# A change to a kernel

A Trainium2 kernel in Tile. Each change is traced through the code before it is run; then its result is given, and at the end why.

## The inputs

From the reference program:

~~~python
D_MODEL = 2048
BATCH = 1
SEQ = 256
DEPTH = 1
CTX_LEN = 256
GRID_W = 64
D_CONV = D_MODEL // 2
CONV_WIDTH = 31
CONV_PAD = (CONV_WIDTH - 1) // 2
D_HGRN = D_MODEL // 2
HGRN_HEAD_DIM = 128
HGRN_HEADS = D_HGRN // HGRN_HEAD_DIM
HGRN_CHUNK = 64
D_FF = 4 * D_MODEL
N_MOD = 6
EPS = 1e-6
D_IN = 5 * D_HGRN + 2 * D_CONV + 2 * D_MODEL
kernel_name = 'hybrid_conformer_hgrn2_diffusion_block'
_drawn_inputs = setup_inputs
def setup_inputs(seed: int = 0) -> dict:
    key = jax.random.key(seed)
    ks = jax.random.split(key, 24)
    f32 = jnp.float32
    def nrm(k, shape, scale):
        return jax.random.normal(k, shape, f32) * scale
    def gain(k, shape):
        return 1.0 + 0.05 * jax.random.normal(k, shape, f32)
    return {
        'x': nrm(ks[0], (BATCH, SEQ, D_MODEL), 1.0),
        'c': nrm(ks[1], (BATCH, D_MODEL), 1.0),
        'ctx': nrm(ks[2], (BATCH, CTX_LEN, D_MODEL), 1.0),
        'c_ctx': nrm(ks[3], (D_MODEL,), 1.0),
        'w_mod': nrm(ks[4], (DEPTH, D_MODEL, N_MOD * D_MODEL), 0.5 * D_MODEL ** -0.5),
        'b_mod': nrm(ks[5], (DEPTH, N_MOD * D_MODEL), 0.02),
        'norm_pre_mix': gain(ks[6], (DEPTH, D_MODEL)),
        'norm_post_mix': gain(ks[7], (DEPTH, D_MODEL)),
        'norm_pre_mlp': gain(ks[8], (DEPTH, D_MODEL)),
        'norm_post_mlp': gain(ks[9], (DEPTH, D_MODEL)),
        'w_in': nrm(ks[10], (DEPTH, D_MODEL, D_IN), D_MODEL ** -0.5),
        'conv_dw_w': nrm(ks[11], (DEPTH, CONV_WIDTH, D_CONV), CONV_WIDTH ** -0.5),
        'conv_dw_b': nrm(ks[12], (DEPTH, D_CONV), 0.02),
        'conv_ln_g': gain(ks[13], (DEPTH, D_CONV)),
        'conv_ln_b': nrm(ks[14], (DEPTH, D_CONV), 0.02),
        'conv_pw_w': nrm(ks[15], (DEPTH, D_CONV, D_MODEL), D_CONV ** -0.5),
        'hgrn_lb_logits': nrm(ks[16], (2, DEPTH + 1, D_HGRN), 0.5),
        'hgrn_norm_g': gain(ks[17], (DEPTH, D_HGRN)),
        'hgrn_out_w': nrm(ks[18], (DEPTH, D_HGRN, D_MODEL), D_HGRN ** -0.5),
        'w_out': nrm(ks[19], (DEPTH, D_MODEL, D_MODEL), D_MODEL ** -0.5),
        'mlp_w1': nrm(ks[20], (DEPTH, D_MODEL, D_FF), D_MODEL ** -0.5),
        'mlp_w2': nrm(ks[21], (DEPTH, D_FF, D_MODEL), D_FF ** -0.5),
    }
def setup_inputs(seed=0):
    import zlib
    import numpy as np
    out = dict(_drawn_inputs(seed))
    spreads = {}
    factors = {'ctx': 5.557,
     'c_ctx': 6.981,
     'norm_pre_mix': 3.022,
     'norm_post_mix': 3.584,
     'norm_pre_mlp': 3.554,
     'norm_post_mlp': 3.82,
     'conv_dw_b': 20.792,
     'conv_ln_g': 23.655,
     'conv_ln_b': 61.48,
     'hgrn_lb_logits': 6.371,
     'hgrn_norm_g': 5.442}
    for name, (base, spread) in spreads.items():
        noise = np.random.default_rng([zlib.crc32(name.encode()), seed]).standard_normal(out[name].shape)
        drawn = base * np.exp(spread * noise) if base else spread * noise
        out[name] = __import__('jax').numpy.asarray(drawn.astype(out[name].dtype))
    for name, factor in factors.items():
        out[name] = (out[name] * factor).astype(out[name].dtype)
    return out
~~~

## The kernel

This version passes the check below.

~~~python
import collections
from contextlib import ExitStack
import numpy as np
import concourse.bass as bass
import concourse.tile as tile
from concourse import mybir
F32 = mybir.dt.float32
F32R = mybir.dt.float32r
I32 = mybir.dt.int32
U8 = mybir.dt.uint8
AF = mybir.ActivationFunctionType
ALU = mybir.AluOpType
P = 128
T = 256
D = 2048
KT = D // P
DH = 1024
NH = 8
CW = 31
PAD = 15
GW = 64
ROWS = T // GW
EPS = 1e-6
TW = 1024
PAGE = 1032
NPAGE = 29
AHEAD = 3
PB = 4
LIVE = 3
_PACK = [("c", 16), ("cc", 16), ("bmod", 96), ("g_pm", 16), ("g_qm", 16), ("g_pl", 16), ("g_ql", 16),
         ("dww", 8 * CW), ("dwb", 8), ("lng", 8), ("lnb", 8), ("lbl", 32), ("hng", 8), ("ident", 128), ("sel", 2)]
_OFF = {}
_o = 0
for _n, _w in _PACK:
    _OFF[_n] = (_o, _w)
    _o += _w
NPACK = _o
LEVELS = (1, 2, 4, 8, 16, 32, 64)
class Stream:
    def __init__(self, kn):
        self.kn = kn
        self.items = []
        self.done = 0
        self.ready = collections.deque()
    def add(self, ap, paged=False):
        self.items.append((ap, None, paged))
    def add_gemv(self, ap, fn):
        self.items.append((ap, fn, False))
    def prepare(self):
        ap, fn, paged = self.items[self.done]
        self.done += 1
        kn = self.kn
        nc = kn.nc
        raw = kn.wp.tile([P, TW], F32, name="raw", tag="raw", bufs=5)
        nc.sync.dma_start(raw, ap)
        if fn is not None:
            fn(raw)
            return
        if paged:
            hi, lo = (kn.page(F32R, "wpage")[:, :TW] for i in range(2))
        else:
            hi = kn.wp.tile([P, TW], F32R, name="whi", tag="whi", bufs=AHEAD)
            lo = kn.wp.tile([P, TW], F32R, name="wlo", tag="wlo", bufs=AHEAD)
        nc.scalar.activation(out=hi, in_=raw, func=AF.Copy)
        kn.los.append(nc.vector.tensor_tensor(lo, raw, hi.bitcast(F32), op=ALU.subtract))
        self.ready.append((hi, lo))
    def next(self):
        while len(self.ready) < AHEAD and self.done < len(self.items):
            self.prepare()
        while self.done < len(self.items) and self.items[self.done][1] is not None:
            self.prepare()
        return self.ready.popleft()
class Kernel:
    def __init__(self, ctx, tc, a, out):
        self.tc = tc
        self.nc = tc.nc
        self.a = a
        self.out = out
        self.wp = ctx.enter_context(tc.tile_pool(name="wp", bufs=1))
        self.pg = ctx.enter_context(tc.tile_pool(name="pg", bufs=1))
        self.sp = ctx.enter_context(tc.tile_pool(name="sp", bufs=1))
        self.cp = ctx.enter_context(tc.tile_pool(name="cp", bufs=1))
        self.ps = ctx.enter_context(tc.tile_pool(name="ps", bufs=1, space=bass.MemoryType.PSUM))
        self.bg = collections.deque()
        self.los = []
        self.credit = 0.0
    def push(self, gen):
        self.bg.append(gen)
        return gen
    def pump(self, us):
        self.credit = max(self.credit, min(self.credit + us, 6.0))
        for gen in list(self.bg)[:LIVE]:
            while self.credit > 0:
                try:
                    if True:
                        with self.tc.issue_after(self.los[-1 - 1].ins):
                            cost = next(gen)
                    else:
                        cost = next(gen)
                except StopIteration:
                    self.bg.remove(gen)
                    break
                if cost is None:
                    break
                self.credit -= cost
    def finish(self, gen):
        while gen in self.bg:
            self.credit = 100.0
            self.pump(0.0)
        self.credit = 0.0
    def page(self, dt, name):
        return self.pg.tile([P, PAGE], dt, name=name, tag="page", bufs=NPAGE)
    def bank(self):
        return self.ps.tile([P, 512], F32, name="bank", tag="bank", bufs=8)
    def small(self, n, name):
        if n <= T:
            return self.sp.tile([P, T], F32, name=name, tag="t1", bufs=8)[:, :n]
        if n <= 512:
            return self.sp.tile([P, 512], F32, name=name, tag="t2", bufs=8)[:, :n]
        return self.page(F32, name)[:, :n]
    def at(self, pages, b, n=1):
        return pages[b // PB][:, (b % PB) * T:(b % PB + n) * T]
    def pages(self, n, dt, name):
        return [self.page(dt, f"{name}{j}") for j in range(n)]
    def split(self, src, hi, lo):
        self.nc.scalar.activation(out=hi, in_=src, func=AF.Copy)
        self.nc.vector.tensor_tensor(lo, src, hi.bitcast(F32), op=ALU.subtract)
    def mm3(self, out, w, x, first, last):
        nc = self.nc
        nc.tensor.matmul(out, w[0], x[0], start=first, stop=False)
        nc.tensor.matmul(out, w[0], x[1], start=False, stop=False)
        nc.tensor.matmul(out, w[1], x[0], start=False, stop=last)
    def mm3r(self, out, x, w, first, last):
        nc = self.nc
        nc.tensor.matmul(out, x[0], w[0], start=first, stop=False)
        nc.tensor.matmul(out, x[0], w[1], start=False, stop=False)
        nc.tensor.matmul(out, x[1], w[0], start=False, stop=last)
    def blocks(self, n, x, nk, evac, us, group=2, first=0):
        for b0 in range(first, first + n, group):
            acc = self.bank()
            for j in range(group):
                o = acc[:, j * T:(j + 1) * T]
                for h in range(nk // 8):
                    hi, lo = self.stream.next()
                    for k8 in range(8):
                        k = 8 * h + k8
                        s = slice(k8 * P, (k8 + 1) * P)
                        self.mm3(o, (hi[:, s], lo[:, s]), x(k), k == 0, k == nk - 1)
                    if h < nk // 8 - 1 or j < group - 1:
                        self.pump(us)
            evac(b0, acc)
            self.pump(us)
    def rows(self, x, nk, evac, us):
        accs = [self.bank() for _ in range(4)]
        for k in range(nk):
            hi, lo = self.stream.next()
            for b in range(8):
                s = slice(b * P, (b + 1) * P)
                self.mm3(accs[b // 2][:, (b % 2) * T:(b % 2 + 1) * T], (hi[:, s], lo[:, s]), x(k), k == 0 and b % 2 == 0, k == nk - 1 and b % 2 == 1)
            if k < nk - 1:
                self.pump(us)
        for j in range(4):
            evac(2 * j, accs[j])
        self.pump(us)
    def tokens(self, x, evac, us):
        nc = self.nc
        for g in range(2):
            accs = [self.bank() for _ in range(4)]
            for k in range(KT):
                hi, lo = self.stream.next()
                xh, xl = x(k)
                for tb in range(2):
                    ts_ = slice(tb * P, (tb + 1) * P)
                    for j in range(2):
                        self.mm3r(accs[2 * tb + j], (xh[:, ts_], xl[:, ts_]), (hi[:, j * 512:(j + 1) * 512], lo[:, j * 512:(j + 1) * 512]), k == 0, k == KT - 1)
                if k < KT - 1:
                    self.pump(us)
            for tb in range(2):
                for j in range(2):
                    evac(tb, 2 * g + j, accs[2 * tb + j])
            self.pump(us)
    def cut(self, pages, tb, c):
        return pages[2 * tb + c // 2][:, (c % 2) * 512:(c % 2 + 1) * 512]
    def squares(self, out, src):
        junk = self.small(512, "junk")
        self.nc.scalar.activation(out=junk, in_=src, func=AF.Square, accum_out=out)
    def rstd_tok(self, parts):
        r = self.cp.tile([P, 2], F32, name="rtok", tag="rtok", bufs=4)
        self.nc.vector.tensor_reduce(r, parts.rearrange("p (t n) -> p t n", t=2), axis=mybir.AxisListType.X, op=ALU.add)
        self.rstd(r, r, 1.0 / D)
        return r
    def spread(self, cols, pages):
        nc = self.nc
        for j in range(4):
            ps = self.bank()
            for i in range(4):
                dg = self.small(P, "diag")
                nc.vector.tensor_scalar(out=dg, in0=self.v["ident"], scalar1=cols[:, 4 * j + i:4 * j + i + 1], scalar2=None, op0=ALU.mult)
                nc.tensor.matmul(ps[:, i * P:(i + 1) * P], self.ones, dg, start=True, stop=True)
            nc.scalar.copy(out=pages[j // 2][:, (j % 2) * 512:(j % 2 + 1) * 512], in_=ps)
            yield 1.4
    def rstd(self, ms, out, scale):
        nc = self.nc
        nc.scalar.activation(out=out, in_=ms, func=AF.Sqrt, scale=scale, bias=self.eps)
        nc.vector.reciprocal(out=out, in_=out)
    def run(self):
        nc, a = self.nc, self.a
        pack = self.cp.tile([P, NPACK], F32, name="pack")
        nc.sync.dma_start(pack, a["pack"])
        self.v = {n: pack[:, o:o + w] for n, (o, w) in _OFF.items()}
        v = self.v
        self.ones = self.cp.tile([P, P], F32, name="ones")
        nc.vector.memset(self.ones, 1.0)
        self.mean = self.cp.tile([P, P], F32, name="mean")
        nc.vector.memset(self.mean, 1.0 / DH)
        self.eps = self.cp.tile([P, 1], F32, name="eps")
        nc.vector.memset(self.eps, EPS)
        self.vp = []
        self.modv = self.cp.tile([P, 6 * KT], F32, name="modv")
        cc = pack[:, 0:32]
        sc = self.cp.tile([P, 32], F32, name="silu_c")
        nc.scalar.activation(out=sc, in_=cc, func=AF.Sigmoid)
        nc.vector.tensor_tensor(sc, sc, cc, op=ALU.mult)
        self.sc = sc
        s4 = self.cp.tile([P, KT * 4], F32R, name="s4")
        s4v = s4.rearrange("p (k f) -> p f k", f=4)
        for i in range(2):
            self.split(sc[:, i * 16:(i + 1) * 16], s4v[:, 2 * i, :], s4v[:, 2 * i + 1, :])
        lbl = v["lbl"].rearrange("p (d l h) -> p d l h", d=2, l=2)
        self.lb = self.cp.tile([P, 16], F32, name="lb")
        self.lbm = self.cp.tile([P, 16], F32, name="lbm")
        mx = self.cp.tile([P, 16], F32, name="lb_mx")
        e2 = self.cp.tile([P, 32], F32, name="lb_e")
        e2v = e2.rearrange("p (l d h) -> p l d h", l=2, d=2)
        mxv = mx.rearrange("p (d h) -> p d h", d=2)
        nc.vector.tensor_tensor(mxv, lbl[:, :, 0, :], lbl[:, :, 1, :], op=ALU.max)
        for l in range(2):
            nc.vector.tensor_tensor(e2v[:, l], lbl[:, :, l, :], mxv, op=ALU.subtract)
        nc.scalar.activation(out=e2, in_=e2, func=AF.Exp)
        nc.vector.tensor_tensor(mx, e2[:, 0:16], e2[:, 16:32], op=ALU.add)
        nc.vector.reciprocal(out=mx, in_=mx)
        nc.vector.tensor_tensor(self.lb, e2[:, 0:16], mx, op=ALU.mult)
        nc.vector.tensor_scalar(out=self.lbm, in0=self.lb, scalar1=-1.0, scalar2=1.0, op0=ALU.mult, op1=ALU.add)
        st = self.stream = Stream(self)
        steps = []
        n = 0
        for c in range(4):
            for which in (1, 0):
                for kq in range(8):
                    steps.append((c, which, kq))
                    st.add(a["wm0"][(4 * which + c) * 8 + kq])
                    if kq % 4 == 3 and (c, which, kq) >= (1, 0, 0) and (c, -which, kq) >= (1, -1, 7):
                        steps.append(None)
                        if n % 2 == 0:
                            st.add(a["wi0"][n // 2], paged=True)
                        n += 1
        for j in range((n + 1) // 2, 8):
            st.add(a["wi0"][j])
        gem = [(i, k, h) for i in range(4) for h in range(2) for k in range(KT)]
        gq = collections.deque(gem)
        def gemv(n):
            for _ in range(n):
                if gq:
                    i, k, h = gq.popleft()
                    st.add_gemv(a["wm1"][(i * KT + k) * 2 + h], lambda raw, i=i, k=k, h=h: self.gemv(raw, i, k, h))
        def w_in(b):
            for h in range(2):
                st.add(a["wi1"][2 * b + h])
        for j in range(8, 16):
            st.add(a["wi0"][j])
            gemv(1)
        for b in range(16, 24):
            w_in(b)
            gemv(1)
        for h in range(8):
            w_in(h)
            gemv(2)
            w_in(8 + h)
            gemv(2)
        for b in [*range(40, 48), *range(32, 40), *range(24, 32), *range(48, 80)]:
            w_in(b)
            if b % 7 < 2:
                gemv(1)
        for nm in ("who", "wpw"):
            for b in range(16):
                st.add(a[nm][b])
                if b % 2 == 0:
                    gemv(1)
        for b in range(32):
            st.add(a["wo"][b])
            if b % 2 == 0 and len(gq) > 2 * KT:
                gemv(1)
        assert len(gq) == 2 * KT
        def w1(q):
            for b in range(32):
                st.add(a["w1"][q * 32 + b])
                if b % 6 == 5:
                    gemv(1)
        def w2(q):
            for b in range(32):
                st.add(a["w2"][q * 32 + b])
                if b % 6 == 5:
                    gemv(1)
        for q in range(4):
            w1(q)
            w2(q)
        assert not gq
        bc = lambda r, n: r.rearrange("p (o t) -> p o t", o=1).broadcast_to([P, n, T])
        xt = [self.pages(4, F32, "x") for i in range(2)]
        hh, hl = ([self.pages(4, F32R, "h") for i in range(2)] for j in range(2))
        r4 = self.cp.tile([P, 4], F32, name="r4")
        def norms():
            ssq = self.cp.tile([P, 8], F32, name="ssq0")
            junk = self.page(F32, "junk")[:, :TW]
            for n in range(9):
                if n < 8:
                    i, tb, h = n // 4, n // 2 % 2, n % 2
                    nc.sync.dma_start(xt[i][2 * tb + h][:, :TW], a[("x", "ctx")[i]][tb * P:(tb + 1) * P, h * TW:(h + 1) * TW])
                if n:
                    nc.scalar.activation(out=junk, in_=xt[(n - 1) // 4][(n - 1) % 4][:, :TW], func=AF.Square, accum_out=ssq[:, n - 1:n])
                yield
            nc.vector.tensor_reduce(r4, ssq.rearrange("p (t n) -> p t n", n=2), axis=mybir.AxisListType.X, op=ALU.add)
            self.rstd(r4, r4, 1.0 / D)
            yield
        def hx(i):
            return lambda k: (self.at(hh[i], k), self.at(hl[i], k))
        A = self.cp.tile([P, 2 * KT], F32, name="A")
        Av = A.rearrange("p (i k) -> p i k", i=2)
        B = self.cp.tile([P, 2 * KT], F32, name="B")
        Bv = B.rearrange("p (i k) -> p i k", i=2)
        values = self.values(0, hx)
        turn = self.turn(xt, r4, [Av[:, 0], Av[:, 1]], [Bv[:, 0], Bv[:, 1]], hh, hl)
        def modulate(ch, which, ps):
            row = self.small(512, "row")[0:4, :]
            nc.scalar.copy(out=row, in_=ps[0:4, :])
            yield
            pt = self.bank()
            for j in range(4):
                nc.tensor.matmul(pt[:, 2 * j:2 * j + 2], row[:, j * P:(j + 1) * P], v["sel"][0:4, :], start=True, stop=True)
            dst = Av if which else Bv
            ks = slice(4 * ch, 4 * ch + 4)
            bm = v["bmod"][:, which * KT + 4 * ch:which * KT + 4 * ch + 4]
            for i in range(2):
                nc.vector.tensor_tensor(dst[:, i, ks], pt[:, 0:8].rearrange("p (j i) -> p i j", i=2)[:, i], bm, op=ALU.add)
                if which:
                    nc.vector.scalar_tensor_tensor(dst[:, i, ks], dst[:, i, ks], 1.0, v["g_pm"][:, ks], op0=ALU.add, op1=ALU.mult)
            if not which:
                yield
                next(turn)
                yield
                next(turn)
        late = iter(())
        normed = norms()
        for step in steps:
            if step is None:
                next(values)
                continue
            ch, which, kq = step
            if kq == 0:
                ps = self.bank()
            if ch == 0:
                next(normed, None)
            if kq in (1, 3, 5):
                next(late, None)
            hi, lo = st.next()
            for k2 in range(2):
                k = 2 * kq + k2
                s = slice(k2 * 512, (k2 + 1) * 512)
                w = s4[:, 4 * k:4 * k + 4]
                nc.tensor.matmul(ps[0:4, :], w, hi[:, s], start=(k == 0), stop=False)
                nc.tensor.matmul(ps[0:4, :], w, lo[:, s], start=False, stop=(k == KT - 1))
            if kq == 7:
                late = modulate(ch, which, ps)
                next(late)
        next(values)
        for _ in late:
            pass
        masks = self.cp.tile([P, 7 * P], U8, name="masks")
        mi = self.page(I32, "masks_in")[:, :7 * P]
        nc.gpsimd.dma_start(mi, a["masks"])
        nc.vector.tensor_copy(masks, mi)
        self.masks = masks.rearrange("p (l t) -> p l t", l=7)
        hlat = hx(0)
        for _ in values:
            pass
        for _ in self.values(1, hx):
            pass
        self.qp = self.pages(2, F32, "q")
        def ev_q(b, acc):
            sg = self.small(512, "sg")
            nc.scalar.activation(out=sg, in_=acc, func=AF.Sigmoid)
            nc.vector.scalar_tensor_tensor(self.at(self.qp, b, 2), acc, P ** -0.5, sg, op0=ALU.mult, op1=ALU.mult)
        self.blocks(8, hlat, KT, ev_q, 1.2)
        self.on = []
        self.ended = 0
        heads = []
        for h in range(NH):
            aL, aC = self.bank(), self.bank()
            for d in range(2):
                for hf in range(2):
                    hi, lo = st.next()
                    for i, o in ((1, aC), (0, aL)):
                        for k8 in range(8):
                            k = 8 * hf + k8
                            s = slice(k8 * P, (k8 + 1) * P)
                            self.mm3(o[:, d * T:(d + 1) * T], (hi[:, s], lo[:, s]), hx(i)(k), k == 0, k == KT - 1)
                        if (d, hf, i) != (1, 1, 0):
                            self.pump(1.95)
            e = self.page(F32, "fg")
            nc.scalar.activation(out=e[:, T:3 * T], in_=aL, func=AF.Sigmoid)
            nc.scalar.activation(out=e[:, :TW].rearrange("p (i t) -> p i t", t=T)[:, 0::3, :], in_=aC.rearrange("p (d t) -> p d t", d=2), func=AF.Sigmoid)
            heads.append(self.push(self.head(h, e, self.vp[h // 4])))
            if h > 2:
                self.finish(heads[h - 3])
            self.pump(1.95)
        cgp = self.pages(2, F32, "cg")
        def ev_cg(b, acc):
            nc.scalar.activation(out=self.at(cgp, b, 2), in_=acc, func=AF.Sigmoid)
        self.blocks(8, hlat, KT, ev_cg, 1.1)
        uh = self.pages(2, F32, "uh")
        uv = self.page(F32, "uv")
        RW = GW + 2 * PAD
        uhv = []
        for u in uh:
            nc.gpsimd.memset(u[:, :2 * ROWS * RW], 0.0)
            uhv += [u[:, j * ROWS * RW:(j + 1) * ROWS * RW].rearrange("p (r w) -> p r w", r=ROWS) for j in range(2)]
        uvv = uv[:, :4 * T].rearrange("p (b t) -> p b t", b=4)
        def ev_cv(b, acc):
            sg = self.at(cgp, b, 2)
            if b < 4:
                for j in range(2):
                    nc.vector.tensor_tensor(uhv[b + j][:, :, PAD:PAD + GW], acc[:, j * T:(j + 1) * T].rearrange("p (r w) -> p r w", r=ROWS),
                                            sg[:, j * T:(j + 1) * T].rearrange("p (r w) -> p r w", r=ROWS), op=ALU.mult)
            else:
                nc.vector.tensor_tensor(uvv[:, b - 4:b - 2, :], acc.rearrange("p (b t) -> p b t", b=2), sg.rearrange("p (b t) -> p b t", b=2), op=ALU.mult)
        self.blocks(8, hlat, KT, ev_cv, 1.1)
        conv = self.push(self.conv(uhv, uvv))
        self.sg = self.pages(2, F32, "silu_g")
        def ev_g(b, acc):
            sg = self.small(512, "sg")
            nc.scalar.activation(out=sg, in_=acc, func=AF.Sigmoid)
            for j in range(2):
                s = slice(j * T, (j + 1) * T)
                nc.vector.scalar_tensor_tensor(self.at(self.sg, b + j), acc[:, s], v["hng"][:, b + j:b + j + 1], sg[:, s], op0=ALU.mult, op1=ALU.mult)
        self.blocks(8, hlat, KT, ev_g, 1.1)
        for j in range(2):
            heads.append(self.push(self.readout(j)))
        gp = [[], []]
        def ev_gate(i):
            def ev(b, acc):
                if b % PB == 0:
                    gp[i].append(self.page(F32, "gate"))
                nc.scalar.activation(out=self.at(gp[i], b, 2), in_=acc, func=AF.Sigmoid)
            return ev
        self.blocks(16, hlat, KT, ev_gate(0), 1.1)
        self.blocks(16, hlat, KT, ev_gate(1), 1.1)
        for g in heads:
            self.finish(g)
        def ev_ho(b, acc):
            y = self.at(gp[1], b, 2)
            nc.vector.tensor_tensor(y, acc, y, op=ALU.mult)
        rx = lambda k: (self.at(self.rh, k), self.at(self.rl, k))
        self.blocks(16, rx, 8, ev_ho, 1.2)
        self.finish(conv)
        zh, zl = self.pages(4, F32R, "zh"), self.pages(4, F32R, "zl")
        def ev_pw(b, acc):
            z, y = self.at(gp[0], b, 2), self.at(gp[1], b, 2)
            nc.vector.tensor_tensor(z, acc, z, op=ALU.mult)
            nc.vector.tensor_tensor(z, z, y, op=ALU.add)
            self.split(z, self.at(zh, b, 2), self.at(zl, b, 2))
        cx = lambda k: (self.at(self.ch, k), self.at(self.cl, k))
        self.blocks(16, cx, 8, ev_pw, 1.2)
        xr = self.pages(4, F32, "xr")
        for j in range(4):
            nc.gpsimd.dma_start(xr[j][:, :TW], a["x"][(j // 2) * P:(j // 2 + 1) * P, (j % 2) * TW:(j % 2 + 1) * TW])
        yp = self.pages(4, F32, "y")
        mv = self.modv.rearrange("p (i k) -> p i k", k=KT)
        gain = self.cp.tile([P, KT], F32, name="gain")
        grow = self.pages(2, F32, "gain_row")
        ssq = self.cp.tile([P, 8], F32, name="ssq")
        def add_spread(i, g):
            nc.vector.tensor_tensor(gain, mv[:, i], v[g], op=ALU.mult)
            return self.push(self.spread(gain, grow))
        spread = add_spread(2, "g_qm")
        def ev_wo(tb, c, acc):
            self.finish(spread)
            self.squares(ssq[:, 4 * tb + c:4 * tb + c + 1], acc)
            nc.vector.tensor_tensor(self.cut(yp, tb, c), acc, grow[c // 2][:, (c % 2) * 512:(c % 2 + 1) * 512], op=ALU.mult)
        zx = lambda k: (self.at(zh, k), self.at(zl, k))
        self.tokens(zx, ev_wo, 1.4)
        A2 = self.cp.tile([P, KT], F32, name="A2")
        nc.vector.scalar_tensor_tensor(A2, mv[:, 4], 1.0, v["g_pl"], op0=ALU.add, op1=ALU.mult)
        r = self.rstd_tok(ssq)
        ssq2 = self.cp.tile([P, 8], F32, name="ssq2")
        for tb in range(2):
            for c in range(4):
                x1 = self.cut(xr, tb, c)
                nc.vector.scalar_tensor_tensor(x1, self.cut(yp, tb, c), r[:, tb:tb + 1], x1, op0=ALU.mult, op1=ALU.add)
                self.squares(ssq2[:, 4 * tb + c:4 * tb + c + 1], x1)
        r = self.rstd_tok(ssq2)
        h2h, h2l = self.pages(4, F32R, "h2h"), self.pages(4, F32R, "h2l")
        turn = self.turn([xr], r, [A2], [mv[:, 3]], [h2h], [h2l])
        next(turn)
        next(turn)
        def h2_first(k):
            if k % 2 == 0:
                next(turn, None)
            return h2x(k)
        h2x = lambda k: (self.at(h2h, k), self.at(h2l, k))
        y2 = self.pages(4, F32, "y2")
        hid = {}
        def up(q):
            uh_, ul_ = [], []
            hid[q] = (uh_, ul_)
            def ev(b, acc):
                if b % PB == 0:
                    uh_.append(self.page(F32R, "hidh"))
                    ul_.append(self.page(F32R, "hidl"))
                r = self.small(512, "relu")
                nc.scalar.activation(out=r, in_=acc, func=AF.Relu)
                sq = self.small(512, "rsq")
                nc.scalar.activation(out=sq, in_=r, func=AF.Square)
                self.split(sq, self.at(uh_, b, 2), self.at(ul_, b, 2))
            self.rows(h2x if q else h2_first, KT, ev, 1.4)
            self.blocks(8, h2x, KT, ev, 1.4, first=8)
        def down(q):
            uh_, ul_ = hid[q]
            def ev(tb, c, acc):
                y = self.cut(y2, tb, c)
                if q == 0:
                    nc.scalar.copy(out=y, in_=acc)
                elif q < 3:
                    nc.vector.tensor_tensor(y, acc, y, op=ALU.add)
                else:
                    self.finish(spread)
                    s = self.small(512, "ysum")
                    nc.vector.tensor_tensor(s, acc, y, op=ALU.add)
                    self.squares(ssq[:, 4 * tb + c:4 * tb + c + 1], s)
                    nc.vector.tensor_tensor(y, s, grow[c // 2][:, (c % 2) * 512:(c % 2 + 1) * 512], op=ALU.mult)
            self.tokens(lambda k: (self.at(uh_, k), self.at(ul_, k)), ev, 1.4)
        for q in range(3):
            up(q)
            down(q)
        up(3)
        spread = add_spread(5, "g_ql")
        down(3)
        r = self.rstd_tok(ssq)
        for tb in range(2):
            for c in range(4):
                x1 = self.cut(xr, tb, c)
                nc.vector.scalar_tensor_tensor(x1, self.cut(y2, tb, c), r[:, tb:tb + 1], x1, op0=ALU.mult, op1=ALU.add)
                nc.sync.dma_start(self.out[tb * P:(tb + 1) * P, c * 512:(c + 1) * 512], x1)
    def turn(self, xs, r, A, B, hh, hl):
        nc = self.nc
        dg = self.small(2 * P * len(xs), "diag")
        for j in range(2 * len(xs)):
            nc.vector.tensor_scalar(out=dg[:, j * P:(j + 1) * P], in0=self.v["ident"], scalar1=r[:, j:j + 1], scalar2=None, op0=ALU.mult)
        for k in range(0, KT, 2):
            for i, x in enumerate(xs):
                ps = self.bank()
                for j in range(2):
                    for tb in range(2):
                        o = (k + j) % 8 * P
                        nc.tensor.matmul(ps[:, j * T + tb * P:j * T + (tb + 1) * P], x[2 * tb + k // 8][:, o:o + P], dg[:, (2 * i + tb) * P:(2 * i + tb + 1) * P],
                                         start=True, stop=True)
                t = self.small(512, "turned")
                for j in range(2):
                    nc.scalar.activation(out=t[:, j * T:(j + 1) * T], in_=ps[:, j * T:(j + 1) * T], func=AF.Identity, scale=A[i][:, k + j:k + j + 1], bias=B[i][:, k + j:k + j + 1])
                self.split(t, self.at(hh[i], k, 2), self.at(hl[i], k, 2))
            yield
    def gemv(self, raw, i, k, h):
        nc = self.nc
        if k == 0:
            self.accv = self.page(F32, "gacc")
        acc = self.accv[:, :TW]
        s = self.sc[:, k:k + 1]
        if k == 0:
            nc.vector.tensor_scalar(out=acc, in0=raw, scalar1=s, scalar2=None, op0=ALU.mult)
        else:
            nc.vector.scalar_tensor_tensor(acc, raw, s, acc, op0=ALU.mult, op1=ALU.add)
        if k == KT - 1:
            self.bg.appendleft(self.gathered(acc, (2 + i) * KT + 8 * h))
    def gathered(self, acc, o):
        yield None
        nc = self.nc
        ps = self.bank()
        for j in range(8):
            nc.tensor.matmul(ps[:, j:j + 1], acc[:, j * P:(j + 1) * P], self.ones[:, 0:1], start=True, stop=True)
        nc.vector.tensor_tensor(self.modv[:, o:o + 8], ps[:, 0:8], self.v["bmod"][:, o:o + 8], op=ALU.add)
    def values(self, ch, hx):
        nc = self.nc
        accs = [self.bank() for _ in range(4)]
        for kq in range(8):
            hi, lo = self.stream.next()
            for k2 in range(2):
                k = 2 * kq + k2
                s = slice(k2 * 512, (k2 + 1) * 512)
                for i in range(2):
                    xh, xl = hx(i)(k)
                    for tb in range(2):
                        ts_ = slice(tb * P, (tb + 1) * P)
                        o = accs[2 * i + tb]
                        nc.tensor.matmul(o, xh[:, ts_], hi[:, s], start=(k == 0), stop=False)
                        nc.tensor.matmul(o, xh[:, ts_], lo[:, s], start=False, stop=False)
                        nc.tensor.matmul(o, xl[:, ts_], hi[:, s], start=False, stop=(k == KT - 1))
                if k2 == 0:
                    yield
            if kq == 7:
                self.vp.append(self.pages(2, F32, f"v{ch}"))
                for i in range(2):
                    for tb in range(2):
                        nc.scalar.copy(out=self.vp[ch][i][:, tb * 512:(tb + 1) * 512], in_=accs[2 * i + tb])
            yield
    def head(self, h, e, vp):
        nc = self.nc
        ev = e[:, :TW].rearrange("p (i t) -> p i t", t=T)
        for d in range(2):
            s = e[:, 2 * d * T:2 * (d + 1) * T]
            nc.vector.tensor_scalar(out=s, in0=s, scalar1=self.lbm[:, 8 * d + h:8 * d + h + 1], scalar2=self.lb[:, 8 * d + h:8 * d + h + 1],
                                    op0=ALU.mult, op1=ALU.add)
        yield 0.7
        x6 = self.sp.tile([P, 6 * T], F32, name="x6", tag="x6", bufs=2)
        nc.scalar.activation(out=x6[:, 0:2 * T], in_=e[:, 0:2 * T], func=AF.Copy, scale=-1.0, bias=1.0)
        nc.scalar.activation(out=x6[:, 4 * T:6 * T], in_=e[:, 2 * T:4 * T], func=AF.Copy, scale=-1.0, bias=1.0)
        q = self.at(self.qp, h)
        nc.vector.tensor_tensor(x6[:, 2 * T:4 * T].rearrange("p (i t) -> p i t", t=T), ev[:, 2:0:-1, :],
                                q.rearrange("p (o t) -> p o t", o=1).broadcast_to([P, 2, T]), op=ALU.mult)
        ks = self.small(T, "ksum")
        nc.vector.tensor_tensor(ks, x6[:, T:2 * T], x6[:, 4 * T:5 * T], op=ALU.add)
        yield 1.0
        sc = self.small(512, "sc")
        sc4 = sc.rearrange("p (c t) -> p c t", c=4)
        def halves(o, step, n, m):
            return bass.AP(x6.tensor, x6.offset + o, [x6.ap[0], [2 * m, n // (2 * m)], [step + m, 2], [1, m]])
        for n, m in enumerate((0, 1, 2, 4, 8, 16, 32, 64, 128)):
            if 0 < m < 128:
                left = self.small(T, "left")
                nc.scalar.copy(out=left.rearrange("p (n s m) -> p n s m", s=2, m=m), in_=halves(T, 3 * T, T, m))
            yield None
            ps = self.bank()
            for b in range(2):
                if m == 0:
                    w, r = ks[:, b * P:(b + 1) * P], q[:, b * P:(b + 1) * P]
                elif m < 128:
                    w, r = left[:, b * P:(b + 1) * P], halves(2 * T + b * P, T, P, m)
                else:
                    w = x6[:, T:T + P] if b == 0 else x6[:, 4 * T + P:5 * T]
                    r = x6[:, 3 * T + P:4 * T] if b == 0 else x6[:, 2 * T:2 * T + P]
                nc.tensor.matmul(ps[:, b * P:(b + 1) * P], w, r, start=True, stop=True)
            pv = ps[:, :T].rearrange("p (b t) -> p b t", b=2)
            if m == 0:
                nc.scalar.copy(out=sc4[:, 0::3, :], in_=pv)
            elif m == 128:
                nc.scalar.copy(out=sc4[:, 1:3, :], in_=pv)
            else:
                nc.vector.copy_predicated(sc4[:, 0::3, :], self.masks[:, n - 1:n, :].broadcast_to([P, 2, P]), pv)
            if m == 0:
                continue
            lo = x6[:, 0:3 * T].rearrange("p (n w) -> p n w", w=2 * m)[:, :, 0:m]
            hi = x6[:, 3 * T:6 * T].rearrange("p (n w) -> p n w", w=2 * m)[:, :, m:2 * m]
            d = e[:, 0:4 * T].rearrange("p (n w) -> p n w", w=2 * m)
            nb = 3 * T // (2 * m)
            no = T // (2 * m)
            nc.vector.tensor_tensor(lo, lo, d[:, 0:nb, m:m + 1].broadcast_to([P, nb, m]), op=ALU.mult)
            nc.vector.tensor_tensor(hi, hi, d[:, no:no + nb, 0:1].broadcast_to([P, nb, m]), op=ALU.mult)
            if m < 128:
                nc.vector.tensor_tensor(d[:, :, 0:1], d[:, :, 0:1], d[:, :, m:m + 1], op=ALU.mult)
            yield 1.4
        yield None
        pt = self.bank()
        for j, o in enumerate((0, P, 5 * T, 5 * T + P)):
            nc.tensor.transpose(out=pt[:, j * P:(j + 1) * P], in_=x6[:, o:o + P], identity=self.v["ident"])
        kt = self.small(512, "kt")
        nc.scalar.copy(out=kt, in_=pt)
        yield None
        c = (h % 4) * P
        ps = self.bank()
        for d in range(2):
            for tb in range(2):
                nc.tensor.matmul(ps[:, d * P:(d + 1) * P], kt[:, (2 * d + tb) * P:(2 * d + tb + 1) * P],
                                 vp[1][:, tb * 512 + c:tb * 512 + c + P], start=(tb == 0), stop=(tb == 1))
        st = self.small(T, "state")
        nc.scalar.copy(out=st, in_=ps[:, 0:T])
        yield None
        po = self.bank()
        o = po[:, :T]
        for d in range(2):
            nc.tensor.matmul(o, st[:, d * P:(d + 1) * P], x6[:, (3 - d) * T:(4 - d) * T], start=(d == 0), stop=False)
        for sb in range(2):
            nc.tensor.matmul(o, vp[0][:, sb * 512 + c:sb * 512 + c + P], sc[:, sb * T:(sb + 1) * T], start=False, stop=(sb == 1))
        if h % PB == 0:
            self.on.append(self.page(F32, "o"))
        nc.scalar.copy(out=self.at(self.on, h), in_=o)
        self.ended += 1
    def readout(self, j):
        nc = self.nc
        while self.ended < 4 * (j + 1):
            yield None
        o, ms = self.on[j][:, :TW], self.page(F32, "oms")[:, :TW]
        nc.scalar.activation(out=ms, in_=o, func=AF.Square)
        yield None
        for i in range(2):
            s = ms[:, i * 512:(i + 1) * 512]
            ps = self.bank()
            nc.tensor.matmul(ps, self.ones, s, start=True, stop=True)
            nc.scalar.activation(out=s, in_=ps, func=AF.Sqrt, scale=1.0 / P, bias=self.eps)
            nc.vector.reciprocal(out=s, in_=s)
            yield 3.3
        nc.vector.tensor_tensor(o, o, ms, op=ALU.mult)
        yield 1.1
        nc.vector.tensor_tensor(o, o, self.sg[j][:, :TW], op=ALU.mult)
        yield 1.1
        if j == 0:
            self.rh, self.rl = self.pages(2, F32R, "rh"), self.pages(2, F32R, "rl")
        self.split(o, self.rh[j][:, :TW], self.rl[j][:, :TW])
        yield 1.1
    def conv(self, uhv, uvv):
        nc, v = self.nc, self.v
        y = self.pages(2, F32, "conv")
        dww = v["dww"].rearrange("p (b w) -> p b w", b=8)
        out = lambda b: self.at(y, b).rearrange("p (r w) -> p r w", r=ROWS)
        n = 0
        for w in (PAD, *(w for w in range(CW) if w != PAD)):
            for b in range(4):
                src, c = uhv[b][:, :, w:w + GW], dww[:, b, w:w + 1]
                if w == PAD:
                    nc.vector.tensor_scalar(out=out(b), in0=src, scalar1=c, scalar2=v["dwb"][:, b:b + 1], op0=ALU.mult, op1=ALU.add)
                else:
                    nc.vector.scalar_tensor_tensor(out(b), src, c, out(b), op0=ALU.mult, op1=ALU.add)
                n += 1
                if n % 4 == 0:
                    yield 1.6
        for b in range(4, 8):
            o, u = out(b), uvv[:, b - 4, :].rearrange("p (r w) -> p r w", r=ROWS)
            nc.vector.tensor_scalar(out=o, in0=u, scalar1=dww[:, b, PAD:PAD + 1], scalar2=v["dwb"][:, b:b + 1], op0=ALU.mult, op1=ALU.add)
            for dr in (-3, -2, -1, 1, 2, 3):
                r0, r1 = max(0, -dr), min(ROWS, ROWS - dr)
                nc.vector.scalar_tensor_tensor(o[:, r0:r1], u[:, r0 + dr:r1 + dr], dww[:, b, PAD + dr:PAD + dr + 1], o[:, r0:r1], op0=ALU.mult, op1=ALU.add)
            yield 1.6
        bc = lambda r: r.rearrange("p (o t) -> p o t", o=1).broadcast_to([P, PB, T])
        kt_ = lambda pg: pg[:, :TW].rearrange("p (b t) -> p b t", b=PB)
        def mean(src):
            m = self.bank()
            for j in range(2):
                red = self.small(T, "lnred")
                nc.vector.tensor_reduce(red, kt_(src[j]).rearrange("p b t -> p t b"), axis=mybir.AxisListType.X, op=ALU.add)
                nc.tensor.matmul(m[:, :T], self.mean, red, start=(j == 0), stop=(j == 1))
            return m
        m = mean(y)
        yield 2.2
        mu = self.small(T, "lnmu")
        nc.scalar.copy(out=mu, in_=m[:, :T])
        for j in range(2):
            nc.vector.tensor_tensor(kt_(y[j]), kt_(y[j]), bc(mu), op=ALU.subtract)
        yield 2.2
        sq = self.pages(2, F32, "lnsq")
        for j in range(2):
            nc.scalar.activation(out=sq[j][:, :TW], in_=y[j][:, :TW], func=AF.Square)
        m = mean(sq)
        yield 2.2
        self.rstd(m[:, :T], mu, 1.0)
        for j in range(2):
            nc.vector.tensor_tensor(kt_(y[j]), kt_(y[j]), bc(mu), op=ALU.mult)
        yield 2.2
        for b in range(8):
            o = self.at(y, b)
            nc.vector.tensor_scalar(out=o, in0=o, scalar1=v["lng"][:, b:b + 1], scalar2=v["lnb"][:, b:b + 1], op0=ALU.mult, op1=ALU.add)
        yield 1.6
        self.ch, self.cl = self.pages(2, F32R, "convh"), self.pages(2, F32R, "convl")
        for b in range(0, 8, 2):
            o, e = self.at(y, b, 2), self.at(sq, b, 2)
            nc.scalar.activation(out=e, in_=o, func=AF.Sigmoid)
            nc.vector.tensor_tensor(o, o, e, op=ALU.mult)
            self.split(o, self.at(self.ch, b, 2), self.at(self.cl, b, 2))
            yield 1.2
_IN = [("pack", (P, NPACK), F32), ("x", (T, D), F32), ("ctx", (T, D), F32), ("masks", (P, 7 * P), I32),
       ("wm0", (64, P, TW), F32), ("wm1", (128, P, TW), F32), ("wi0", (16, P, TW), F32), ("wi1", (160, P, TW), F32),
       ("wpw", (16, P, TW), F32), ("who", (16, P, TW), F32), ("wo", (32, P, TW), F32), ("w1", (128, P, TW), F32), ("w2", (128, P, TW), F32)]
def _masks():
    i = np.arange(P)
    s, t = i[:, None], i[None, :]
    out = []
    for m in LEVELS:
        out.append((s // (2 * m) == t // (2 * m)) & (s // m != t // m))
    return np.concatenate([o.astype(np.int32) for o in out], axis=1)
def kernel(x, c, ctx, c_ctx, w_mod, b_mod, norm_pre_mix, norm_post_mix, norm_pre_mlp, norm_post_mlp,
           w_in, conv_dw_w, conv_dw_b, conv_ln_g, conv_ln_b, conv_pw_w, hgrn_lb_logits, hgrn_norm_g,
           hgrn_out_w, w_out, mlp_w1, mlp_w2):
    import concourse.bacc as bacc
    from concourse.bass_utils import run_bass_kernel_spmd
    f = lambda v: np.ascontiguousarray(np.asarray(v))
    cols = lambda v: f(v).reshape(-1, P).T
    def cb(w):
        w = f(w)
        kt, n = w.shape[0] // P, w.shape[1] // P
        return w.reshape(kt // 8, 8, P, n, P).transpose(3, 0, 2, 1, 4).reshape(-1, P, TW)
    def rows(w):
        n = w.shape[0] // P
        return w.reshape(n, P, 2, TW).transpose(2, 0, 1, 3).reshape(-1, P, TW)
    def both(w):
        n = w.shape[0] // P
        return np.concatenate([w[:, :TW].reshape(n, P, TW), cb(w[:, TW:])], axis=0)
    def row(w):
        w = f(w)
        return w.reshape(8, 2, P, w.shape[1] // 512, 512).transpose(3, 0, 2, 1, 4).reshape(-1, P, TW)
    sel = np.zeros((P, 2), np.float32)
    sel[0:2, 0] = 1.0
    sel[2:4, 1] = 1.0
    parts = {
        "c": cols(c), "cc": cols(c_ctx), "bmod": cols(b_mod), "g_pm": cols(norm_pre_mix), "g_qm": cols(norm_post_mix),
        "g_pl": cols(norm_pre_mlp), "g_ql": cols(norm_post_mlp),
        "dww": f(conv_dw_w)[0].reshape(CW, 8, P).transpose(2, 1, 0).reshape(P, 8 * CW),
        "dwb": cols(conv_dw_b), "lng": cols(conv_ln_g), "lnb": cols(conv_ln_b), "lbl": cols(hgrn_lb_logits), "hng": cols(hgrn_norm_g),
        "ident": np.eye(P, dtype=np.float32), "sel": sel,
    }
    wm, wi, w1, w2 = f(w_mod)[0], f(w_in)[0], f(mlp_w1)[0], f(mlp_w2)[0]
    arrays = {
        "pack": np.concatenate([parts[n] for n, _ in _PACK], axis=1),
        "x": f(x)[0],
        "ctx": f(ctx)[0],
        "masks": _masks(),
        "wm0": row(wm[:, :2 * D]),
        "wm1": wm[:, 2 * D:].reshape(KT, P, 4, 2, TW).transpose(2, 0, 3, 1, 4).reshape(-1, P, TW),
        "wi0": row(wi[:, :DH]),
        "wi1": cb(wi[:, DH:]),
        "wpw": cb(f(conv_pw_w)[0]),
        "who": cb(f(hgrn_out_w)[0]),
        "wo": rows(f(w_out)[0]),
        "w1": np.concatenate([both(w1[:, i * D:(i + 1) * D]) for i in range(4)], axis=0),
        "w2": np.concatenate([rows(w2[i * D:(i + 1) * D]) for i in range(4)], axis=0),
    }
    arrays = {k: np.ascontiguousarray(v) for k, v in arrays.items()}
    nc = bacc.Bacc("TRN2", target_bir_lowering=False, num_devices=1)
    a = {n: nc.dram_tensor(n, s, dt, kind="ExternalInput").ap() for n, s, dt in _IN}
    out = nc.dram_tensor("out", (T, D), F32, kind="ExternalOutput").ap()
    with tile.TileContext(nc) as tc, ExitStack() as ctx_:
        Kernel(ctx_, tc, a, out).run()
    r = run_bass_kernel_spmd(nc, [arrays], core_ids=[0])
    o = np.asarray(r.results[0]["out"])
    return o.reshape(1, T, D)
~~~

## The check

Each version is built for the chip and then run in the instruction-level simulator with its race detector on. The run must end, and the outputs must be finite and agree with the reference within bounds. A version can fail by a data race, a semaphore race, a deadlock, NaN or inf, wrong values, a read of memory that it has not written, or a refusal by the build. The simulator fills memory that was never written with NaN and refuses most reads of bytes that still belong to an earlier tile. Tile gives a tile its slot at its first write; tiles of one tag take their slots in the order in which the code first writes them, while other ready work may be reordered; a deadlock over slots is found when the kernel is built. The race detector takes semaphore waits and drains, with what follows from them, as order. Queue order serves between TensorE's matmuls and transposes, except in the row-tile case below; on another engine it does not order a compute instruction's write after an earlier compute instruction's read, whatever the distance. It also counts as data races, when nothing orders them, two engines on one PSUM bank and 32-partition quadrant, reads included; two matmuls from different row tiles of one tiling mode into one bank and quadrant; and two Pool instructions in which different Q7 cores both read or both write the same 16 partitions, the cores being counted from each operand's start partition. A wait on an engine's compute instruction covers its earlier compute instructions. Most reads of SBUF or PSUM bytes last written under another tensor's name are refused, padding included.

## Change 1, to the kernel above

~~~diff
--- before.py
+++ after.py
@@ -88,7 +88,7 @@
         self.bg.append(gen)
         return gen
     def pump(self, us):
-        self.credit = max(self.credit, min(self.credit + us, 6.0))
+        self.credit = max(self.credit, min(self.credit + us, 3.0))
         for gen in list(self.bg)[:LIVE]:
             while self.credit > 0:
                 try:
@@ -416,7 +416,7 @@
         cgp = self.pages(2, F32, "cg")
         def ev_cg(b, acc):
             nc.scalar.activation(out=self.at(cgp, b, 2), in_=acc, func=AF.Sigmoid)
-        self.blocks(8, hlat, KT, ev_cg, 1.1)
+        self.blocks(8, hlat, KT, ev_cg, 0.9)
         uh = self.pages(2, F32, "uh")
         uv = self.page(F32, "uv")
         RW = GW + 2 * PAD
@@ -433,7 +433,7 @@
                                             sg[:, j * T:(j + 1) * T].rearrange("p (r w) -> p r w", r=ROWS), op=ALU.mult)
             else:
                 nc.vector.tensor_tensor(uvv[:, b - 4:b - 2, :], acc.rearrange("p (b t) -> p b t", b=2), sg.rearrange("p (b t) -> p b t", b=2), op=ALU.mult)
-        self.blocks(8, hlat, KT, ev_cv, 1.1)
+        self.blocks(8, hlat, KT, ev_cv, 0.9)
         conv = self.push(self.conv(uhv, uvv))
         self.sg = self.pages(2, F32, "silu_g")
         def ev_g(b, acc):
@@ -442,7 +442,7 @@
             for j in range(2):
                 s = slice(j * T, (j + 1) * T)
                 nc.vector.scalar_tensor_tensor(self.at(self.sg, b + j), acc[:, s], v["hng"][:, b + j:b + j + 1], sg[:, s], op0=ALU.mult, op1=ALU.mult)
-        self.blocks(8, hlat, KT, ev_g, 1.1)
+        self.blocks(8, hlat, KT, ev_g, 0.9)
         for j in range(2):
             heads.append(self.push(self.readout(j)))
         gp = [[], []]
@@ -452,8 +452,8 @@
                     gp[i].append(self.page(F32, "gate"))
                 nc.scalar.activation(out=self.at(gp[i], b, 2), in_=acc, func=AF.Sigmoid)
             return ev
-        self.blocks(16, hlat, KT, ev_gate(0), 1.1)
-        self.blocks(16, hlat, KT, ev_gate(1), 1.1)
+        self.blocks(16, hlat, KT, ev_gate(0), 0.9)
+        self.blocks(16, hlat, KT, ev_gate(1), 0.9)
         for g in heads:
             self.finish(g)
         def ev_ho(b, acc):
~~~

### Trace

1. Hunks.
 - `pump`: the clamp falls from 6.0 to 3.0, which changes how many background steps are emitted between foreground blocks.
 - `ev_cg`, `ev_cv`, `ev_g` and both `ev_gate` calls: `us` falls from 1.1 to 0.9.
 - No shape, tag or operand changes. Emission order changes, and with it the live count in tags "page" (29), "x6" (2), "t1"/"t2" (8) and "bank" (8).

2. Clamp and forced runs. `finish` sets `self.credit = 100.0` and calls `pump(0.0)`; `max(100, min(100, 3.0))` stays 100, so forcing still works. Steps cost at most 3.3 and need only credit > 0, so no generator can starve for ever.

3. "x6" has 2 buffers while LIVE is 3. Question: can a third head write its x6 before the first head ends? That would put its `ks` (t1) ahead of the first head's later `left` (t1) and close a cycle. A head's steps are 0.7, 1.0 (x6 written), None, None, then eight of 1.4 each followed by None, then two more None and the end.
 - Credit is 3.0 when head 0 is pushed; its first pump leaves 1.3.
 - Iteration 1: m0, then m=1..32 over seven pumps, each leaving 1.6. The eighth pump does m64, and head 1 spends 0.7+1.0 (-0.1).
 - Iteration 2: head 0 ends at the fourth pump. Head 2 writes x6 at the eighth, when only head 1 is still live.
 - Iteration 3: head 1 ends at pump 5. `finish(heads[0])` finds it gone and sets credit 0; pump 8 (1.95) does head 2's m32, then head 3's 0.7 (-0.15).
 - Iteration 4: head 3 writes x6 at pump 1, head 2 ends at pump 6.
 - Iterations 5, 6, 7 settle: the older head ends at the end of the iteration (pump 8), the next does m8, and the new one spends only 0.7. Its x6 comes one pump later (two for head 7), as the second live one.
 So there are never three x6 tiles at once, and `finish(heads[h-3])` never has to force.

4. After the loop, head 6 has m16..m128 left (5.6) and head 7 has 12.2: 17.8 in all. The cg and cv blocks give 16 pumps each, 32 × 0.9 = 28.8, so both heads end during cv and credit climbs back to 3.0 before `conv` is pushed. The readouts' `while self.ended < 4 * (j + 1)` is therefore met.

5. "page" inside the loop. Worst at h=6 by code: h pages 16, v 4, q 2, fg 4, o 1, gacc 1 = 28, or 29 with a second gacc while `gathered` waits two pumps. At h=7, v is down to 2. The limit of 29 holds.

6. "page" with a slower conv. Its cost is 31×1.6 + 4×1.6 + 4×2.2 + 1.6 + 4×1.2 = 71.2. Available after cv: 3.0 + 0.9n, with n up to 16+32+32 = 80.
 - Middle, n≈52, uh still live: hlat 8, gates 5, sg 2, o 2, gacc 1, uh 2, uv 1, y 2 = 23.
 - convh/convl are first written at n=71: hlat 8, gates 7, sg 2, o 2, gacc 1, y 2, lnsq 2, then 2 more = 26.
 - n=74 adds their second pages after y[0] and lnsq[0] are done: 26.
 - n=76, after the last gate page: conv ends, 8+8+2+2+1+4 = 25, then one oms = 26.
 Would a start at credit 0 break this? Conv then ends at n=80; before pump 76 the count is 8+8+2+2+1+2+2+2 = 27. It still fits, with a second gacc too.

7. Readouts. Conv yields no None, so `r0` starts at n=76. At the end of the gates, r0 has emitted both 3.3 steps. `for g in heads: self.finish(g)` completes both before `rx` reads `self.rh`. rh/rl are written after the last hlat read in code: gates 8, sg 2, o 2, oms 1, gacc 1, conv 4, plus 4 = 22 at most.

8. `finish(conv)` still precedes `self.ch`. Conv's `m` bank is held over one yield beside a single accumulator of `blocks`, well under 8. For t2, two heads hold two `sc` and two `kt` plus one `sg`; t1 holds mu, lnred and a few head tiles.

9. modv, which no `finish` guards. The 96th gemv follows wo item 30, prepared when item 28 is popped (g=1, k=12). The pumps at k=12 and k=13 have credit (1.4 each after the reset to 0), so `gathered` writes before `mv[:, 4]` is read. For index 5, the last two gemvs fall early in w1(3), with many pumps before `add_spread(5, "g_ql")`. `spread` is finished inside both evacuations.

10. Forecast. Arithmetic is untouched, and Tile derives the waits from the new order. The riskiest place is the two-slot x6, closed by the hand run of step 3; next is the page count at the late conv, closed at 27 or 28 of 29. A pass is expected.

Verdict before the run: it passes the check (chance of passing: 90 in 100).

### Result

The version passed the check.

## Why change 1 passed

A near version deadlocked:

~~~text
DeadlockException: Deadlock detected!
Tile x6_3960 (needed by I-3961, InstActivation from kernel.py::623) is waiting for a slot of tag 'x6' (without tag= or offset=, a tile's tag is its name) of pool 'sp' (bufs=2); all of that tag's slots are held by x6_3386, x6_3712.
Tile whi_4391 (needed by I-4393, InstActivation from kernel.py::64) is waiting for a slot of tag 'whi' (without tag= or offset=, a tile's tag is its name) of pool 'wp' (bufs=3); all of that tag's slots are held by whi_4145, whi_4217, whi_4298.
[cut]
~~~

From that version to this one:

~~~diff
--- before.py
+++ after.py
@@ -89,5 +89,5 @@
         return gen
     def pump(self, us):
-        self.credit = max(self.credit, min(self.credit + us, 1.5))
+        self.credit = max(self.credit, min(self.credit + us, 3.0))
         for gen in list(self.bg)[:LIVE]:
             while self.credit > 0:
~~~

The two x6 slots were most at risk. `head` takes x6 from `bufs=2` right after `yield 0.7`, while `LIVE = 3` lets three heads be stepped. By the code, a third x6 emitted while two heads are unfinished, both with a "t1" tile still to write, closes a cycle: its `ks` reads it and is first written in tag "t1" before the oldest head's later "t1" tile, and x6 frees only when that head ends.

At 3.0, walked by hand, a loop pump can pay one head's 1.4 and another's step. From h=5 on, the oldest live head ends on the last pump of each iteration, while the new one spends only 0.7; its x6 follows one pump later (two for head 7), as the second.

At 1.5 surplus credit is cut off. The same walk puts heads 3 and 4 unfinished at the last pump of h=5; both yield None there, leaving 1.5, so head 5 spends 0.7 and then writes x6. The message shows that state: `x6_3960` waits, both slots held by `x6_3386` and `x6_3712`. Their being heads 5, 3 and 4, and the "t1" edge (head 3's `state` behind head 5's `ksum`), are likely, since the message is cut. The `whi` wait is likely a consequence. Lowering `us` to 0.9 acts only after the head loop.

On a chip. No chip run of this version is shown, and a pass in the simulator leaves that open.

The trace in hindsight. The forecast was right. Step 3 decided it, by pump and slot count; it names the tag the near run jammed on.

False details:
- Step 3, "each leaving 1.6": the m0 pump leaves 3.0.
- Step 4, "both heads end during cv": walked at 0.9 a pump, head 6 ends at the twelfth cg pump; only head 7 ends during cv.
- Step 5, "v 4 ... fg 4" at h=6: head 3 has ended, so v is 2 and fg at most 3 (heads 4, 5, 6), at most 25 pages in all. Nor is h=6 the worst: at h=5 v is still 4, with at most 27 pages.
- Step 6, "uh 2, uv 1, y 2 = 23": y[1] is first written after the last read of uh, so y is 1 there and the count 22.
- Step 6, "3.0 + 0.9n": the first pump is clamped at 3.0, so it is 3.0 + 0.9(n-1); n=71, 74 and 76 become 72, 75 and 77, and so does the 76 in step 7.
- Step 7, "r0 has emitted both 3.3 steps": one; `finish` emits the other.

The pass settles the page and x6 doubts for this build.

To carry over. continued rule: When a change alters the credit cap of a step scheduler, walk the pumps and check that no new generator writes a tile of a tag with fewer slots than live generators while unfinished ones hold all its slots and each still has to write a tile of another tag (here "t1") whose next tile the new one writes from it.
